# A change to a kernel

A Trainium2 kernel in Tile for eight cores. Each change is traced through the code before it is run; then its result is given, and at the end why.

## The inputs

From the reference program:

~~~python
D_MODEL = 1024
BATCH = 1
SEQ = 1024
DEPTH = 1
N_META = 16
DA_HEADS = 8
DA_HEAD_DIM = 64
DA_VDIM = 2 * DA_HEAD_DIM
DA_WIDTH = DA_HEADS * DA_VDIM
RET_HEADS = 4
RET_QK_DIM = D_MODEL // RET_HEADS
RET_V_DIM = 2 * D_MODEL // RET_HEADS
RET_WIDTH = RET_HEADS * RET_V_DIM
RET_CHUNK = 128
Q_BLOCK = 128
D_FF = 4 * D_MODEL
NORM_EPS = 1e-6
SPLITS = (
    DA_HEADS * 2 * DA_HEAD_DIM,
    DA_HEADS * 2 * DA_HEAD_DIM,
    DA_WIDTH,
    RET_HEADS * RET_QK_DIM,
    RET_HEADS * RET_QK_DIM,
    RET_WIDTH,
    RET_WIDTH,
    D_MODEL,
    D_MODEL,
)
D_IN = sum(SPLITS)
SPLIT_POINTS = tuple(int(c) for c in np.cumsum(SPLITS)[:-1])
kernel_name = "hybrid_diffattn_retention_gated_block"
_drawn_inputs = setup_float32
def setup_float32(seed: int = 0) -> dict:
    key = jax.random.key(0)
    ks = jax.random.split(key, 20)
    f = jnp.float32
    nrm = lambda k, shape, s: jax.random.normal(k, shape, f) * s
    return {
        "x": nrm(ks[0], (BATCH, SEQ, D_MODEL), 1.0),
        "meta_tokens": nrm(ks[1], (N_META, D_MODEL), 1.0),
        "norm_mix_g": 1.0 + nrm(ks[2], (DEPTH, D_MODEL), 0.02),
        "w_in": nrm(ks[3], (DEPTH, D_MODEL, D_IN), D_MODEL ** -0.5),
        "da_lambda_q1": nrm(ks[4], (DEPTH, DA_HEAD_DIM), 0.1),
        "da_lambda_k1": nrm(ks[5], (DEPTH, DA_HEAD_DIM), 0.1),
        "da_lambda_q2": nrm(ks[6], (DEPTH, DA_HEAD_DIM), 0.1),
        "da_lambda_k2": nrm(ks[7], (DEPTH, DA_HEAD_DIM), 0.1),
        "da_head_g": 1.0 + nrm(ks[8], (DEPTH, DA_VDIM), 0.02),
        "w_proj_da": nrm(ks[9], (DEPTH, DA_WIDTH, D_MODEL), DA_WIDTH ** -0.5),
        "w_proj_ret": nrm(ks[10], (DEPTH, RET_WIDTH, D_MODEL), RET_WIDTH ** -0.5),
        "w_out": nrm(ks[11], (DEPTH, D_MODEL, D_MODEL), D_MODEL ** -0.5),
        "norm_mlp_g": 1.0 + nrm(ks[12], (DEPTH, D_MODEL), 0.02),
        "w_up": nrm(ks[13], (DEPTH, D_MODEL, D_FF), D_MODEL ** -0.5),
        "w_down": nrm(ks[14], (DEPTH, D_FF, D_MODEL), D_FF ** -0.5),
        "final_norm_g": 1.0 + nrm(ks[15], (D_MODEL,), 0.02),
    }
def setup_float32(seed=0):
    import zlib
    import numpy as np
    out = dict(_drawn_inputs(seed))
    spreads = {}
    factors = {'norm_mix_g': 2.803,
     'da_lambda_k1': 4.238,
     'da_lambda_q2': 4.444,
     'da_head_g': 6.464,
     'norm_mlp_g': 3.403,
     'final_norm_g': 2.849}
    for name, (base, spread) in spreads.items():
        noise = np.random.default_rng([zlib.crc32(name.encode()), seed]).standard_normal(out[name].shape)
        drawn = base * np.exp(spread * noise) if base else spread * noise
        out[name] = __import__('jax').numpy.asarray(drawn.astype(out[name].dtype))
    for name, factor in factors.items():
        out[name] = (out[name] * factor).astype(out[name].dtype)
    return out
def setup_inputs():
    return {k: jnp.asarray(v).astype(jnp.bfloat16) for k, v in setup_float32(0).items()}
~~~

## The kernel

This version passes the check below.

~~~python
import numpy as np
import ml_dtypes
import concourse.bass as bass
from concourse import mybir
F32 = mybir.dt.float32
BF16 = mybir.dt.bfloat16
ACTF = mybir.ActivationFunctionType
ALU = mybir.AluOpType
AX = mybir.AxisListType
EPS = 1e-6
KB = 1024
P = 128
def input_shard_spec():
    return {}
def _tables():
    ident = np.eye(P, dtype=np.float32)
    q = np.arange(P)[:, None]
    k = np.arange(P)[None, :]
    maskneg = np.where(k <= q, 0.0, -1e30).astype(np.float32)
    mask01 = np.where(k >= q, 1.0, 0.0).astype(np.float32)
    ones = np.ones((P, P), np.float32)
    cmat = np.concatenate([ident, maskneg, mask01, ones], axis=1).astype(ml_dtypes.bfloat16)
    lg = np.log(1.0 - 2.0 ** (-5.0 - np.arange(4, dtype=np.float64)))
    core = np.zeros((8, P, 2), np.float32)
    alib = np.zeros((8, 2, 1040), np.float32)
    kpos = np.concatenate([np.arange(16, 1040), np.arange(16)])
    for c in range(8):
        core[c, :, 0] = lg[c // 2]
        core[c, :, 1] = -lg[c // 2]
        slope = 2.0 ** (-(c + 1.0))
        alib[c, 0] = slope * (kpos // 16) * 16
        alib[c, 1] = slope * (kpos % 16)
    return cmat, core, alib.astype(ml_dtypes.bfloat16)
def kernel(tc, ins, outs):
    nc = tc.nc
    out = outs[0]
    groups = [list(range(8))]
    cmat_np, core_np, alib_np = _tables()
    cmat_d = nc.inline_tensor(cmat_np, name="cmat")
    core_d = nc.inline_tensor(core_np, name="corec")
    alib_d = nc.inline_tensor(alib_np, name="alibc")
    x = ins["x"][0]
    w_in = ins["w_in"][0].rearrange("(ko p) c -> p ko c", p=P)
    with (
        tc.sbuf_pool(name="big", bufs=1) as big,
        tc.sbuf_pool(name="mid", bufs=1) as mid,
        tc.sbuf_pool(name="sb", bufs=1) as sb,
        tc.sbuf_pool(name="st", bufs=4) as st,
        tc.psum_pool(name="pmm", bufs=2) as pmm,
        tc.psum_pool(name="psc", bufs=2) as psc,
        tc.psum_pool(name="ptr", bufs=1) as ptr,
        tc.psum_pool(name="psm", bufs=1) as psm,
        tc.manual_schedule(engines={mybir.EngineType.SP, mybir.EngineType.PE, mybir.EngineType.Activation, mybir.EngineType.DVE}),
    ):
        def bt(name, shape, off_kb, dt=BF16):
            return big.tile(shape, dt, name=name, tag=name, offset=int(off_kb * KB))
        def mt(name, shape, off_b, dt=BF16):
            return mid.tile(shape, dt, name=name, tag=name, offset=off_b)
        pid = nc.sync.partition_id()
        xt = [bt(f"xt{rb}", [P, 1024], 16 + 2 * rb) for rb in range(9)]
        def load_x(rb):
            if rb < 8:
                nc.sync.dma_start(out=xt[rb][:], in_=x[rb * P:(rb + 1) * P, :])
            else:
                nc.sync.dma_start(out=xt[rb][:16], in_=ins["meta_tokens"][:, :])
        cm = sb.tile([P, 4 * P], BF16, name="cm")
        nc.sync.dma_start(out=cm[:], in_=cmat_d[:, :])
        ident, maskneg, mask01, ones = (cm[:, i * P:(i + 1) * P] for i in range(4))
        gmix = sb.tile([P, 8], BF16, name="gmix")
        load_x(0)
        nc.sync.dma_start(out=gmix[:], in_=ins["norm_mix_g"][0].rearrange("(ko p) -> p ko", p=P))
        wv = bt("wv", [P, 8, 384], 80)
        wqa = bt("wqa", [P, 8, 128], 86)
        wka = bt("wka", [P, 8, 128], 88)
        wqr = bt("wqr", [P, 8, 256], 90)
        wkr = bt("wkr", [P, 8, 256], 94)
        wgr = bt("wgr", [P, 8, 256], 98)
        pidx = pid
        nc.sync.dma_start(out=wv[:, :, 0:128], in_=w_in[:, :, bass.ds(pidx * 128 + 2048, 128)])
        nc.sync.dma_start(out=wv[:, :, 128:384], in_=w_in[:, :, bass.ds(pidx * 256 + 5120, 256)])
        for rb in range(1, 4):
            load_x(rb)
        nc.sync.dma_start(out=wqa[:], in_=w_in[:, :, bass.ds(pidx * 128, 128)])
        nc.sync.dma_start(out=wka[:], in_=w_in[:, :, bass.ds(pidx * 128 + 1024, 128)])
        load_x(8)
        for rb in range(4, 8):
            load_x(rb)
        cc = sb.tile([P, 2], F32, name="cc")
        nc.sync.dma_start(out=cc[:], in_=core_d[bass.ds(pidx, 1), :, :].rearrange("o p c -> (o p) c"))
        uT = [bt("uT0", [P, 8, 512], 102), bt("uT1", [P, 8, 512], 110)]
        uTm = bt("uTm", [P, 8, 16], 118)
        qa = [bt(f"qa{c}", [66, 1024], 118.5 + 2 * c) for c in range(2)]
        ka = [bt(f"ka{c}", [66, 1040], 122.5 + 2.5 * c) for c in range(2)]
        qr = bt("qr", [P, 2, 1024], 128)
        kr = bt("kr", [P, 2, 1040], 132)
        v = [bt(f"v{i}", [P, 384], 136.25 + 0.75 * i) for i in range(9)]
        for c in range(2):
            nc.sync.dma_start(out=ka[c][64:66, :], in_=alib_d[bass.ds(pidx, 1), :, :].rearrange("o a k -> (o a) k"))
            nc.gpsimd.memset(qa[c][64:66, :], 1.0)
        lmt = sb.tile([P, 4, 64], BF16, name="lmt")
        for i, n in enumerate(("da_lambda_q1", "da_lambda_k1", "da_lambda_q2", "da_lambda_k2")):
            nc.sync.dma_start(out=lmt[:, i, :], in_=ins[n][0:1, :].broadcast_to([P, 64]))
        hg = sb.tile([P, 1], BF16, name="hg")
        nc.sync.dma_start(out=hg[:], in_=ins["da_head_g"][0].rearrange("(p o) -> p o", o=1))
        nc.sync.dma_start(out=wqr[:], in_=w_in[:, :, bass.ds((pidx >> 1) * 256 + 3072, 256)])
        nc.sync.dma_start(out=wkr[:], in_=w_in[:, :, bass.ds((pidx >> 1) * 256 + 4096, 256)])
        nc.sync.dma_start(out=wgr[:], in_=w_in[:, :, bass.ds(pidx * 256 + 7168, 256)])
        pos = mt("pos", [P, 1040], 0, F32)
        nc.gpsimd.iota(pos[:, 0:1024], [[1, 1024]], base=0, channel_multiplier=0, allow_small_or_imprecise_dtypes=True)
        nc.gpsimd.iota(pos[:, 1024:1040], [[1, 16]], base=-16, channel_multiplier=0, allow_small_or_imprecise_dtypes=True)
        half = sb.tile([P, 8], F32, name="half")
        nc.vector.memset(half[:], -0.5)
        def rsqrt(dst, src, n, w):
            nc.gpsimd.tensor_tensor(dst, src, half[:n, 0:w], ALU.pow)
        op = {}
        xs = {}
        def norm(key, xin, n, tile):
            junk = sb.tile([P, 1024], BF16, name="junk", tag="junk", bufs=1)
            ss = st.tile([P, 1], F32, name="ss")
            nc.scalar.activation(junk[:n], xin[:n], ACTF.Square, scale=1.0 / 32.0, accum_out=ss[:n])
            rs = st.tile([P, 1], F32, name="rs")
            nc.gpsimd.tensor_scalar(ss[:n], ss[:n], EPS, None, ALU.add)
            rsqrt(rs[:n], ss[:n], n, 1)
            nc.vector.tensor_scalar(tile[:n], xin[:n], rs[:n], None, ALU.mult)
            xs[key] = tile
        def flip(key, n, dst, pool, tag):
            pt = pool.tile([P, 8, P], BF16, name="ptp", tag=tag)
            for ko in range(8):
                nc.tensor.transpose(pt[:, ko, :n], xs[key][:n, ko * P:(ko + 1) * P], ident[:n, :n])
            nc.vector.tensor_tensor(dst, pt[:, :, :n], gmix[:, :, None].broadcast_to([P, 8, n]), ALU.mult)
        def ucol(rb):
            return (lambda ko: uTm[:, ko, :]) if rb == 8 else (lambda ko: uT[rb // 4][:, ko, (rb % 4) * P:(rb % 4 + 1) * P])
        def vproj(rb):
            n = 16 if rb == 8 else P
            u = ucol(rb)
            ps = pmm.tile([P, 512], F32, name="ps", tag="mm")
            for ko in range(8):
                nc.tensor.matmul(ps[:n, 0:384], u(ko), wv[:, ko, :], start=ko == 0, stop=ko == 7)
            nc.scalar.activation(v[rb][:n], ps[:n, 0:384], ACTF.Copy)
        def qk_da(w, dst, sc, c):
            ps = pmm.tile([P, 512], F32, name="ps", tag="mm")
            for ko in range(8):
                nc.tensor.matmul(ps[:], w[:, ko, :], uT[c][:, ko, :], start=ko == 0, stop=ko == 7)
            for j in range(2):
                nc.scalar.activation(dst[j][0:64, c * 512:(c + 1) * 512], ps[64 * j:64 * j + 64, :], ACTF.Copy, scale=sc)
        def k_meta():
            ps = pmm.tile([P, 512], F32, name="ps", tag="mm")
            for ko in range(8):
                nc.tensor.matmul(ps[:, 0:16], wka[:, ko, :], uTm[:, ko, :], start=ko == 0, stop=ko == 7)
            for j in range(2):
                nc.scalar.activation(ka[j][0:64, 1024:1040], ps[64 * j:64 * j + 64, 0:16], ACTF.Copy)
        for rb in range(8):
            op[f"A{rb}"] = lambda rb=rb: norm(rb, xt[rb], P, bt(f"xs{rb % 2}", [P, 1024], 43 + 2 * (rb % 2)))
            op[f"B{rb}"] = lambda rb=rb: flip(rb, P, uT[rb // 4][:, :, (rb % 4) * P:(rb % 4 + 1) * P], *((psc, "sc") if rb < 4 else (ptr, "tr")))
        op["A8"] = lambda: norm(8, xt[8], 16, sb.tile([P, 1024], BF16, name="xs", tag="xs"))
        op["B8"] = lambda: flip(8, 16, uTm[:], ptr, "tr")
        for rb in range(9):
            op[f"V{rb}"] = lambda rb=rb: vproj(rb)
        for c in range(2):
            op[f"Q{c}"] = lambda c=c: qk_da(wqa, qa, 0.125, c)
            op[f"K{c}"] = lambda c=c: qk_da(wka, ka, 1.0, c)
        op["Km"] = k_meta
        tabs = {}
        def decay():
            tq = bt("tq", [P, 1024], 34, F32)
            tk = bt("tk", [P, 1040], 38, F32)
            nc.scalar.activation(tq[:], pos[:, 0:1024], ACTF.Exp, scale=cc[:, 0:1])
            nc.scalar.activation(tk[:], pos[:], ACTF.Exp, scale=cc[:, 1:2])
            tabs["q"], tabs["k"] = tq, tk
        op["T"] = decay
        wgt = [bt("wga", [P, 8, 1024], 48), bt("wgb", [P, 8, 1024], 64)]
        for g in range(2):
            nc.sync.dma_start(out=wgt[g][:], in_=w_in[:, :, 9216 + g * 1024:10240 + g * 1024])
        xo = sb.tile([P, 1024], BF16, name="xo")
        nc.sync.dma_start(out=xo[:], in_=x[bass.ds(pid * P, P), :])
        wpa = bt("wpa", [P, 8, 1024], 0)
        nc.sync.dma_start(out=wpa[:], in_=ins["w_proj_da"][0].rearrange("(ko p) c -> p ko c", p=P))
        wpr = [bt(f"wpr{g}", [P, 8, 1024], 16 + 16 * g) for g in range(2)]
        def load_wpr(g):
            nc.sync.dma_start(out=wpr[g][:], in_=ins["w_proj_ret"][0].rearrange("(ko p) c -> p ko c", p=P)[:, 8 * g:8 * g + 8, :])
        load_wpr(0)
        gmlp = sb.tile([P, 8], BF16, name="gmlp")
        nc.sync.dma_start(out=gmlp[:], in_=ins["norm_mlp_g"][0].rearrange("(ko p) -> p ko", p=P))
        fgb = sb.tile([P, 1024], BF16, name="fgb")
        nc.sync.dma_start(out=fgb[:], in_=ins["final_norm_g"].rearrange("(o c) -> o c", o=1).broadcast_to([P, 1024]))
        lpr = sb.tile([P, 2, 64], F32, name="lpr")
        nc.vector.tensor_tensor(lpr[:], lmt[:, 0:4:2, :], lmt[:, 1:4:2, :], ALU.mult)
        lsum = sb.tile([P, 2], F32, name="lsum")
        nc.vector.tensor_reduce(lsum[:], lpr[:], AX.X, ALU.add)
        lex = sb.tile([P, 2], F32, name="lex")
        nc.scalar.activation(lex[:], lsum[:], ACTF.Exp)
        nlam = sb.tile([P, 1], F32, name="nlam")
        nc.vector.scalar_tensor_tensor(nlam[:], lex[:, 1:2], -0.2, lex[:, 0:1], ALU.add, ALU.subtract)
        gs = sb.tile([P, 1], F32, name="gs")
        nc.vector.tensor_scalar(gs[:], hg[:], 0.8, None, ALU.mult)
        send_a = sb.tile([P, 8, P], BF16, name="send_a")
        recv_a = sb.tile([P, 8, P], BF16, name="recv_a")
        at = {}
        def scores(i):
            n = 128 * (i + 1)
            w = n + 16
            e = [mt(f"e{c}{i % 2}", [P, 1040], 2080 * (2 * c + i % 2)) for c in range(2)]
            s2 = st.tile([P, 2], F32, name="s2")
            for c in range(2):
                sc = psc.tile([P, 1024], F32, name="sc", tag="sc")
                q = qa[c][:, i * P:(i + 1) * P]
                hi = min(w, 1024)
                for a in range(0, hi, 512):
                    b = min(a + 512, n)
                    last = n <= a + 512
                    if b > a:
                        nc.tensor.matmul(sc[:, a:b], q, ka[c][:, a:b], start=True, stop=not last)
                    if last and a < n:
                        nc.tensor.matmul(sc[:, n - P:n], ident, maskneg, start=False, stop=True)
                    if n < 1024 and a <= n < a + 512:
                        nc.tensor.matmul(sc[:, n:w], q, ka[c][:, 1024:1040], start=True, stop=True)
                nm = st.tile([P, 2], F32, name="nm")
                nc.vector.tensor_reduce(nm[:, 0:1], sc[:, 0:hi], AX.X, ALU.max, negate=True)
                if n == 1024:
                    sm = psm.tile([P, 16], F32, name="sm", tag="sm")
                    nc.tensor.matmul(sm[:], q, ka[c][:, 1024:1040], start=True, stop=True)
                    nc.vector.tensor_reduce(nm[:, 1:2], sm[:], AX.X, ALU.max, negate=True)
                    nc.vector.tensor_tensor(nm[:, 0:1], nm[:, 0:1], nm[:, 1:2], ALU.min)
                    sp = st.tile([P, 2], F32, name="sp")
                    nc.scalar.activation(e[c][:, 0:1024], sc[:], ACTF.Exp, bias=nm[:, 0:1], accum_out=sp[:, 0:1])
                    nc.scalar.activation(e[c][:, 1024:1040], sm[:], ACTF.Exp, bias=nm[:, 0:1], accum_out=sp[:, 1:2])
                    nc.vector.tensor_tensor(s2[:, c:c + 1], sp[:, 0:1], sp[:, 1:2], ALU.add)
                else:
                    nc.scalar.activation(e[c][:, 0:w], sc[:, 0:w], ACTF.Exp, bias=nm[:, 0:1], accum_out=s2[:, c:c + 1])
            at[i] = [e, s2]
        def combine(i):
            e, s2 = at[i]
            w = 128 * (i + 1) + 16
            r2 = st.tile([P, 2], F32, name="r2")
            nc.vector.reciprocal(r2[:], s2[:])
            cf = st.tile([P, 1], F32, name="cf")
            nc.vector.scalar_tensor_tensor(cf[:], s2[:, 0:1], nlam[:], r2[:, 1:2], ALU.mult, ALU.mult)
            nc.vector.scalar_tensor_tensor(e[0][:, 0:w], e[1][:, 0:w], cf[:], e[0][:, 0:w], ALU.mult, ALU.add)
            at[i] = [e, r2]
        def a_flip(i):
            e, r2 = at[i]
            n = 128 * (i + 1)
            pt = ptr.tile([P, 8, P], BF16, name="pt", tag="tr")
            for j in range(i + 1):
                nc.tensor.transpose(pt[:, j, :], e[0][:, j * P:(j + 1) * P], ident)
            aT = mt(f"aT{i % 2}", [P, 9, P], 8320 + 2304 * (i % 2))
            nc.scalar.activation(aT[:, 0:i + 1, :], pt[:, 0:i + 1, :], ACTF.Copy)
            pm = psm.tile([16, P], BF16, name="pm", tag="sm")
            nc.tensor.transpose(pm[:], e[0][:, n:n + 16], ident)
            nc.vector.tensor_copy(aT[0:16, 8, :], pm[:])
            at[i] = [aT, r2]
        def a_out(i):
            aT, r2 = at[i]
            po = psm.tile([P, P], F32, name="po", tag="sm")
            for j in range(i + 1):
                nc.tensor.matmul(po[:], aT[:, j, :], v[j][:, 0:P], start=j == 0, stop=False)
            nc.tensor.matmul(po[:], aT[0:16, 8, :], v[8][0:16, 0:P], start=False, stop=True)
            jk = sb.tile([P, P], BF16, name="jk", tag="jk", bufs=2)
            so = st.tile([P, 1], F32, name="so")
            nc.scalar.activation(jk[:], po[:], ACTF.Square, scale=r2[:, 0:1], accum_out=so[:])
            ro = st.tile([P, 2], F32, name="ro")
            nc.gpsimd.tensor_scalar(ro[:, 0:1], so[:], 1.0 / 128.0, EPS, ALU.mult, ALU.add)
            rsqrt(ro[:, 1:2], ro[:, 0:1], P, 1)
            yb = sb.tile([P, P], BF16, name="yb", tag="yb", bufs=2)
            nc.vector.tensor_scalar(yb[:], po[:], ro[:, 1:2], r2[:, 0:1], ALU.mult, ALU.mult)
            at[i] = yb
        def a_send(i):
            py = psm.tile([P, P], BF16, name="py", tag="sm")
            nc.tensor.transpose(py[:], at[i][:], ident)
            nc.scalar.activation(send_a[:, i, :], py[:], ACTF.Copy, scale=gs[:])
        for i in range(8):
            for t, f in zip("smtoy", (scores, combine, a_flip, a_out, a_send)):
                op[f"{t}{i}"] = lambda i=i, f=f: f(i)
        sg = sb.tile([P, 2, 1024], BF16, name="sg", tag="sg")
        def ret_proj(w, dst, tab, c, d):
            ps = pmm.tile([P, 512], F32, name="ps", tag="mm")
            for ko in range(8):
                nc.tensor.matmul(ps[:], w[:, ko, d * P:(d + 1) * P], uT[c][:, ko, :], start=ko == 0, stop=ko == 7)
            nc.vector.tensor_tensor(dst[:, d, c * 512:(c + 1) * 512], ps[:], tabs[tab][:, c * 512:(c + 1) * 512], ALU.mult)
        def kr_meta():
            for d in range(2):
                ps = pmm.tile([P, 512], F32, name="ps", tag="mm")
                for ko in range(8):
                    nc.tensor.matmul(ps[:, 0:16], wkr[:, ko, d * P:(d + 1) * P], uTm[:, ko, :], start=ko == 0, stop=ko == 7)
                nc.vector.tensor_tensor(kr[:, d, 1024:1040], ps[:, 0:16], tabs["k"][:, 1024:1040], ALU.mult)
        def gr_proj(c, d):
            ps = pmm.tile([P, 512], F32, name="ps", tag="mm")
            for ko in range(8):
                nc.tensor.matmul(ps[:], wgr[:, ko, d * P:(d + 1) * P], uT[c][:, ko, :], start=ko == 0, stop=ko == 7)
            th = sb.tile([P, 512], F32, name="th", tag="th", bufs=2)
            nc.scalar.activation(th[:], ps[:], ACTF.Tanh, scale=0.5)
            nc.vector.scalar_tensor_tensor(sg[:, d, c * 512:(c + 1) * 512], th[:], 1.0, ps[:], ALU.add, ALU.mult)
        for c in range(2):
            for d in range(2):
                op[f"q{c}{d}"] = lambda c=c, d=d: ret_proj(wqr, qr, "q", c, d)
                op[f"k{c}{d}"] = lambda c=c, d=d: ret_proj(wkr, kr, "k", c, d)
                op[f"g{c}{d}"] = lambda c=c, d=d: gr_proj(c, d)
        op["km"] = kr_meta
        wup_d = ins["w_up"][0].rearrange("(ko p) c -> p ko c", p=P)
        wup = {}
        def load_up(g):
            wup[g] = bt(f"up{g}", [P, 8, 1024], 80 + 16 * g)
            nc.sync.dma_start(out=wup[g][:], in_=wup_d[:, :, g * 1024:(g + 1) * 1024])
        def a2a(send, recv):
            with tc.collective(replica_groups=groups, shared_outs=[recv[:]], sems=1) as cx:
                inc = cx.remote_dma_broadcast_einops(recv[:], send[:], remote_sem=cx.sems[0], rearrange="R P S F -> S P R F")
                cx.wait_inc(cx.sems[0], inc, acquire=[recv[:]])
        op["L"] = lambda: (load_wpr(1), load_up(0), load_up(1), load_up(2))
        op["CA"] = lambda: a2a(send_a, recv_a)
        send_r = sb.tile([P, 8, 258], BF16, name="send_r", tag="send_r")
        recv_r = sb.tile([P, 8, 258], BF16, name="recv_r")
        rt = {}
        units = [(c, kb) for c in range(2) for kb in [8] + list(range(4 * c + 4))]
        def ret_s(u):
            c, kb = units[u]
            if kb == 8:
                rt["o", c] = psc.tile([P, 2, 512], F32, name="po2", tag="sc")
            kp = 16 if kb == 8 else P
            c0 = 0 if kb == 8 else max(0, kb * P - c * 512)
            ps = pmm.tile([P, 512], F32, name="ps", tag="mm")
            for d in range(2):
                nc.tensor.matmul(ps[:kp, c0:512], kr[:, d, kb * P:kb * P + kp], qr[:, d, c * 512 + c0:(c + 1) * 512], start=d == 0, stop=d == 1)
            pT = mt(f"pT{u % 4}", [P, 512], 12928 + 1024 * (u % 4))
            f0 = c0
            if kb != 8 and kb >= 4 * c:
                nc.vector.scalar_tensor_tensor(pT[:, c0:c0 + P], ps[:, c0:c0 + P], 1.0 / 16.0, mask01, ALU.mult, ALU.mult)
                f0 = c0 + P
            if f0 < 512:
                if f0 == 0 and u % 2:
                    nc.vector.tensor_scalar(pT[:kp, f0:512], ps[:kp, f0:512], 1.0 / 16.0, None, ALU.mult)
                else:
                    nc.scalar.activation(pT[:kp, f0:512], ps[:kp, f0:512], ACTF.Copy, scale=1.0 / 16.0)
            rt[u] = pT, kp, c0
        def ret_o(u):
            c, kb = units[u]
            pT, kp, c0 = rt[u]
            for e_ in range(2):
                nc.tensor.matmul(rt["o", c][:, e_, c0:512], v[kb][:kp, P + e_ * P:2 * P + e_ * P], pT[:kp, c0:512], start=kb == 8, stop=kb == 4 * c + 3)
        def ret_y(c):
            po2 = rt["o", c]
            osq = sb.tile([P, 2, 512], BF16, name="osq", tag="mT")
            for a in range(2):
                b = 1 - a
                nc.scalar.activation(osq[:, a, :], po2[:, a, :], ACTF.Square)
                nc.vector.tensor_tensor(
                    send_r[:, 4 * c:4 * c + 4, b * P:(b + 1) * P],
                    po2[:, b, :].rearrange("p (s r) -> p s r", s=4),
                    sg[:, b, c * 512:(c + 1) * 512].rearrange("p (s r) -> p s r", s=4), ALU.mult)
            rt["q", c] = osq
        def ret_z(c):
            osq = rt["q", c]
            ps2 = psm.tile([P, 4], F32, name="ps2", tag="sm")
            for j in range(4):
                for e_ in range(2):
                    nc.tensor.matmul(ps2[:, j:j + 1], osq[:, e_, j * P:(j + 1) * P], ones[:, 0:1], start=e_ == 0, stop=e_ == 1)
            nc.vector.tensor_copy(send_r[:, 4 * c:4 * c + 4, 256], ps2[:, 0:4])
            nc.vector.tensor_tensor(send_r[:, 4 * c:4 * c + 4, 257], ps2[:, 0:4], send_r[:, 4 * c:4 * c + 4, 256], ALU.subtract)
        for u in range(len(units)):
            op[f"r{u}"] = lambda u=u: ret_s(u)
            op[f"w{u}"] = lambda u=u: ret_o(u)
        for c in range(2):
            op[f"Y{c}"] = lambda c=c: ret_y(c)
            op[f"Z{c}"] = lambda c=c: ret_z(c)
        op["CR"] = lambda: a2a(send_r, recv_r)
        uo = sb.tile([P, 8, P], BF16, name="uo", tag="uo")
        tg = {}
        def gate(g):
            tg[g] = mt(f"tg{g}", [P, 8, P], 8320 + 2304 * g)
            pg = psc.tile([P, 8, P], F32, name="pg", tag="sc")
            for cb in range(8):
                for ko in range(8):
                    nc.tensor.matmul(pg[:, cb, :], wgt[g][:, ko, cb * P:(cb + 1) * P], uo[:, ko, :], start=ko == 0, stop=ko == 7)
                if cb % 4 == 3:
                    hs = slice(cb - 3, cb + 1)
                    nc.scalar.activation(tg[g][:, hs, :], pg[:, hs, :], ACTF.Tanh, scale=0.5)
        op["XA"] = lambda: norm("o", xo, P, sb.tile([P, 1024], BF16, name="xs", tag="xs"))
        op["XB"] = lambda: flip("o", P, uo[:], ptr, "tr")
        op["G0"] = lambda: gate(0)
        op["G1"] = lambda: gate(1)
        plan = """
            A0 A1 B0 A2 B1 V0 A3 B2 V1 A8 B3 V2 A4 V3 T Q0 B8 K0 V8 Km
            A5 B4 s0 V4 A6 B5 m0 V5 t0 s1 A7 B6 o0 V6 m1 t1 y0 B7 s2 o1 V7 m2 t2 y1 s3 o2
            Q1 m3 t3 y2 K1 o3 s4 y3
            q00 m4 q01 t4 s5 k00 o4 k01 m5 y4 t5 s6 q10 o5 q11 km m6 y5 t6 s7 k10 o6 k11 m7 y6 t7 L
            g00 o7 g01 XA y7 CA g10 XB g11
            r0 r1 w0 r2 w1 r3 w2 r4 w3 r5 w4 Y0 r6 w5 r7 Z0 w6 r8 w7 r9 w8 r10 w9 r11 w10 r12 w11 r13 w12 w13 Y1
            G0 Z1 CR G1
        """
        for t in plan.split():
            op[t]()
        wo = bt("wo", [P, 8, 1024], 48)
        nc.sync.dma_start(out=wo[:], in_=ins["w_out"][0].rearrange("(ko p) c -> p ko c", p=P))
        load_up(3)
        wdn_d = ins["w_down"][0].rearrange("(ko p) c -> p ko c", p=P)
        wdn = [bt(f"dn{g}", [P, 8, 1024], o) for g, o in enumerate((64, 0, 16, 32))]
        for g in range(4):
            nc.sync.dma_start(out=wdn[g][:], in_=wdn_d[:, 8 * g:8 * g + 8, :])
        rr = st.tile([P, 8], F32, name="rr")
        nc.vector.tensor_reduce(rr[:, 0:4], recv_r[:, :, 256:258].rearrange("p (h s) c -> p h s c", s=2), AX.XY, ALU.add)
        nc.vector.tensor_scalar(rr[:, 0:4], rr[:, 0:4], 4.0 / 512.0, 4.0 * EPS, ALU.mult, ALU.add)
        rsqrt(rr[:, 4:8], rr[:, 0:4], P, 4)
        dg = sb.tile([P, 4, P], BF16, name="dg")
        for h in range(4):
            nc.vector.tensor_scalar(dg[:, h, :], ident, rr[:, 4 + h:5 + h], None, ALU.mult)
        prb = pmm.tile([P, 4, P], F32, name="prb", tag="mm")
        yr = sb.tile([P, 8, 2, P], BF16, name="yr", tag="sg")
        g1 = mt("g1", [P, 8, P], 12928, F32)
        pa = psc.tile([P, 8, P], F32, name="pa", tag="sc")
        for cb in range(8):
            for h in range(8):
                nc.tensor.matmul(pa[:, cb, :], wpa[:, h, cb * P:(cb + 1) * P], recv_a[:, h, :], start=h == 0, stop=h == 7)
            if cb == 3:
                nc.tensor.matmul(prb[:].rearrange("p a b -> p (a b)"), ones, dg[:].rearrange("p a b -> p (a b)"), start=True, stop=True)
                for h in range(4):
                    nc.vector.tensor_tensor(
                        yr[:, 2 * h:2 * h + 2, :, :].rearrange("p s e r -> p (s e) r"),
                        recv_r[:, 2 * h:2 * h + 2, 0:256].rearrange("p s (e r) -> p s e r", e=2),
                        prb[:, h, None, None, :].broadcast_to([P, 2, 2, P]), ALU.mult)
        for h in range(2):
            nc.vector.scalar_tensor_tensor(g1[:, 4 * h:4 * h + 4, :], tg[0][:, 4 * h:4 * h + 4, :], 1.0, pa[:, 4 * h:4 * h + 4, :], ALU.add, ALU.mult)
        mT = sb.tile([P, 8, P], BF16, name="mT", tag="mT")
        pr = psc.tile([P, 8, P], F32, name="pr", tag="sc")
        for cb in range(8):
            for k in range(16):
                nc.tensor.matmul(pr[:, cb, :], wpr[k // 8][:, k % 8, cb * P:(cb + 1) * P], yr[:, k // 2, k % 2, :], start=k == 0, stop=k == 15)
            if cb % 4 == 3:
                hs = slice(cb - 3, cb + 1)
                g2 = sb.tile([P, 4, P], F32, name="g2", tag="th", bufs=2)
                nc.vector.scalar_tensor_tensor(g2[:], tg[1][:, hs, :], 1.0, pr[:, hs, :], ALU.add, ALU.mult)
                nc.vector.tensor_tensor(mT[:, hs, :], g1[:, hs, :], g2[:], ALU.add)
        h2 = sb.tile([P, 1024], F32, name="h2", tag="send_r")
        hb = sb.tile([P, 1024], BF16, name="hb", tag="xs")
        u2 = sb.tile([P, 8, P], BF16, name="u2", tag="uo")
        hT = mt("hT", [P, 32, P], 0)
        ph = psc.tile([P, 2, 512], F32, name="ph", tag="sc")
        for kk in range(2):
            for n in range(2):
                cs = slice(n * 512, (n + 1) * 512)
                for k in range(4 * kk, 4 * kk + 4):
                    nc.tensor.matmul(ph[:, n, :], mT[:, k, :], wo[:, k, cs], start=k == 0, stop=k == 7)
                if kk:
                    nc.vector.scalar_tensor_tensor(hb[:, cs], ph[:, n, :], 0.5, xo[:, cs], ALU.mult, ALU.add)
        pu = [pmm.tile([P, 512], F32, name="ps", tag="mm") for _ in range(2)]
        def up(f, ps, kos):
            for j in range(4):
                fb = 4 * f + j
                for ko in kos:
                    nc.tensor.matmul(ps[:, j * P:(j + 1) * P], wup[fb // 8][:, ko, (fb % 8) * P:(fb % 8 + 1) * P], u2[:, ko, :], start=ko == 0 and j == 0, stop=ko == 7 and j == 3)
        def relu2(f, ps):
            rl = sb.tile([P, 512], F32, name="rl", tag="th", bufs=2)
            nc.scalar.activation(rl[:], ps[:], ACTF.Relu)
            nc.vector.tensor_tensor(hT[:, 4 * f:4 * f + 4, :].rearrange("p a r -> p (a r)"), rl[:], rl[:], ALU.mult)
        for n in range(2):
            pt = ptr.tile([P, 4, P], BF16, name="pt", tag="tr") if n == 0 else psm.tile([P, 4, P], BF16, name="pt1", tag="sm")
            hs = slice(4 * n, 4 * n + 4)
            if n:
                for f in range(2):
                    up(f, pu[f], range(4))
            for k in range(4):
                nc.tensor.transpose(pt[:, k, :], hb[:, (4 * n + k) * P:(4 * n + k + 1) * P], ident)
            nc.vector.tensor_tensor(u2[:, hs, :], pt[:], gmlp[:, hs, None].broadcast_to([P, 4, P]), ALU.mult)
        for n in range(2):
            cs = slice(n * 512, (n + 1) * 512)
            nc.vector.scalar_tensor_tensor(h2[:, cs], ph[:, n, :], 0.5, xo[:, cs], ALU.mult, ALU.add)
        for f in range(8):
            if f < 2:
                up(f, pu[f], range(4, 8))
                relu2(f, pu[f])
            else:
                ps = pmm.tile([P, 512], F32, name="ps", tag="mm")
                up(f, ps, range(8))
                relu2(f, ps)
        junk = sb.tile([P, 1024], BF16, name="junk", tag="junk", bufs=1)
        ss = st.tile([P, 1], F32, name="ss")
        nc.scalar.activation(junk[:], h2[:], ACTF.Square, scale=1.0 / 32.0, accum_out=ss[:])
        rs2 = sb.tile([P, 1], F32, name="rs2")
        nc.vector.tensor_scalar(rs2[:], ss[:], EPS, None, ALU.add)
        nc.vector.reciprocal(rs2[:], rs2[:])
        pd = psc.tile([P, 2, 512], F32, name="pd", tag="sc")
        y = sb.tile([P, 1024], F32, name="y", tag="sg")
        yf = sb.tile([P, 1024], F32, name="yf", tag="th2")
        ob = sb.tile([P, 1024], BF16, name="ob", tag="xs")
        s3 = st.tile([P, 2], F32, name="s3")
        for n in range(2):
            cs = slice(n * 512, (n + 1) * 512)
            for fb in range(32):
                nc.tensor.matmul(pd[:, n, :], hT[:, fb, :], wdn[fb // 8][:, fb % 8, cs], start=fb == 0, stop=fb == 31)
            nc.vector.scalar_tensor_tensor(y[:, cs], pd[:, n, :], rs2[:], h2[:, cs], ALU.mult, ALU.add)
            junk = sb.tile([P, 1024], BF16, name="junk", tag="junk", bufs=1)
            nc.scalar.activation(junk[:, cs], y[:, cs], ACTF.Square, scale=1.0 / 32.0, accum_out=s3[:, n:n + 1])
            nc.vector.tensor_tensor(yf[:, cs], y[:, cs], fgb[:, cs], ALU.mult)
        r3 = st.tile([P, 2], F32, name="r3")
        nc.gpsimd.tensor_tensor(r3[:, 0:1], s3[:, 0:1], s3[:, 1:2], ALU.add)
        nc.gpsimd.tensor_scalar(r3[:, 0:1], r3[:, 0:1], EPS, None, ALU.add)
        rsqrt(r3[:, 1:2], r3[:, 0:1], P, 1)
        nc.vector.tensor_scalar(ob[:, 0:640], yf[:, 0:640], r3[:, 1:2], None, ALU.mult)
        nc.scalar.activation(ob[:, 640:1024], yf[:, 640:1024], ACTF.Copy, scale=r3[:, 1:2])
        every = bt("every", [P, 8, 1024], 80)
        with tc.collective(replica_groups=groups, shared_outs=[every[:]], sems=1) as c3:
            inc = c3.remote_dma_broadcast_einops(every[:], ob[:], remote_sem=c3.sems[0], repeat="R P F -> S P R F")
            c3.wait_inc(c3.sems[0], inc, acquire=[every[:]])
        nc.sync.dma_start(out=out[0].rearrange("(r p) f -> p r f", p=P), in_=every[:])
~~~

## The check

Each version is built for the chip and then run in the instruction-level simulator with its race detector on. The run must end, and the outputs must be finite and agree with the reference within bounds. A version can fail by a data race, a semaphore race, a deadlock, NaN or inf, wrong values, a read of memory that it has not written, or a refusal by the build. The simulator fills memory that was never written with NaN and refuses most reads of bytes that still belong to an earlier tile. Tile gives a tile its slot at its first write; tiles of one tag take their slots in the order in which the code first writes them, while other ready work may be reordered; a deadlock over slots is found when the kernel is built.

## Change 1, to the kernel above

~~~diff
--- before.py
+++ after.py
@@ -68,6 +68,7 @@
         ident, maskneg, mask01, ones = (cm[:, i * P:(i + 1) * P] for i in range(4))
         gmix = sb.tile([P, 8], BF16, name="gmix")
         load_x(0)
+        load_x(1)
         nc.sync.dma_start(out=gmix[:], in_=ins["norm_mix_g"][0].rearrange("(ko p) -> p ko", p=P))
         wv = bt("wv", [P, 8, 384], 80)
         wqa = bt("wqa", [P, 8, 128], 86)
@@ -78,12 +79,12 @@
         pidx = pid
         nc.sync.dma_start(out=wv[:, :, 0:128], in_=w_in[:, :, bass.ds(pidx * 128 + 2048, 128)])
         nc.sync.dma_start(out=wv[:, :, 128:384], in_=w_in[:, :, bass.ds(pidx * 256 + 5120, 256)])
-        for rb in range(1, 4):
+        for rb in range(2, 6):
             load_x(rb)
         nc.sync.dma_start(out=wqa[:], in_=w_in[:, :, bass.ds(pidx * 128, 128)])
         nc.sync.dma_start(out=wka[:], in_=w_in[:, :, bass.ds(pidx * 128 + 1024, 128)])
         load_x(8)
-        for rb in range(4, 8):
+        for rb in range(6, 8):
             load_x(rb)
         cc = sb.tile([P, 2], F32, name="cc")
         nc.sync.dma_start(out=cc[:], in_=core_d[bass.ds(pidx, 1), :, :].rearrange("o p c -> (o p) c"))
@@ -114,15 +115,19 @@
             nc.gpsimd.tensor_tensor(dst, src, half[:n, 0:w], ALU.pow)
         op = {}
         xs = {}
-        def norm(key, xin, n, tile):
+        def rstd(dst, src, n, w):
+            nc.gpsimd.tensor_scalar(dst, src, EPS, None, ALU.add)
+            rsqrt(dst, dst, n, w)
+        def norm_sq(key, n):
             junk = sb.tile([P, 1024], BF16, name="junk", tag="junk", bufs=1)
             ss = st.tile([P, 1], F32, name="ss")
-            nc.scalar.activation(junk[:n], xin[:n], ACTF.Square, scale=1.0 / 32.0, accum_out=ss[:n])
+            nc.scalar.activation(junk[:n], xs[key][:n], ACTF.Square, scale=1.0 / 32.0, accum_out=ss[:n])
             rs = st.tile([P, 1], F32, name="rs")
-            nc.gpsimd.tensor_scalar(ss[:n], ss[:n], EPS, None, ALU.add)
-            rsqrt(rs[:n], ss[:n], n, 1)
-            nc.vector.tensor_scalar(tile[:n], xin[:n], rs[:n], None, ALU.mult)
-            xs[key] = tile
+            rstd(rs[:n], ss[:n], n, 1)
+            xs["r", key] = rs
+        def norm_mul(key, n, dst):
+            nc.vector.tensor_scalar(dst[:n], xs[key][:n], xs["r", key][:n], None, ALU.mult)
+            xs[key] = dst
         def flip(key, n, dst, pool, tag):
             pt = pool.tile([P, 8, P], BF16, name="ptp", tag=tag)
             for ko in range(8):
@@ -150,9 +155,13 @@
             for j in range(2):
                 nc.scalar.activation(ka[j][0:64, 1024:1040], ps[64 * j:64 * j + 64, 0:16], ACTF.Copy)
         for rb in range(8):
-            op[f"A{rb}"] = lambda rb=rb: norm(rb, xt[rb], P, bt(f"xs{rb % 2}", [P, 1024], 43 + 2 * (rb % 2)))
-            op[f"B{rb}"] = lambda rb=rb: flip(rb, P, uT[rb // 4][:, :, (rb % 4) * P:(rb % 4 + 1) * P], *((psc, "sc") if rb < 4 else (ptr, "tr")))
-        op["A8"] = lambda: norm(8, xt[8], 16, sb.tile([P, 1024], BF16, name="xs", tag="xs"))
+            xs[rb] = xt[rb]
+            op[f"A{rb}"] = lambda rb=rb: norm_sq(rb, P)
+            op[f"N{rb}"] = lambda rb=rb: norm_mul(rb, P, xt[rb])
+            op[f"B{rb}"] = lambda rb=rb: flip(rb, P, uT[rb // 4][:, :, (rb % 4) * P:(rb % 4 + 1) * P], psc, "sc")
+        xs[8] = xt[8]
+        op["A8"] = lambda: norm_sq(8, 16)
+        op["N8"] = lambda: norm_mul(8, 16, xt[8])
         op["B8"] = lambda: flip(8, 16, uTm[:], ptr, "tr")
         for rb in range(9):
             op[f"V{rb}"] = lambda rb=rb: vproj(rb)
@@ -183,16 +192,18 @@
         nc.sync.dma_start(out=gmlp[:], in_=ins["norm_mlp_g"][0].rearrange("(ko p) -> p ko", p=P))
         fgb = sb.tile([P, 1024], BF16, name="fgb")
         nc.sync.dma_start(out=fgb[:], in_=ins["final_norm_g"].rearrange("(o c) -> o c", o=1).broadcast_to([P, 1024]))
-        lpr = sb.tile([P, 2, 64], F32, name="lpr")
-        nc.vector.tensor_tensor(lpr[:], lmt[:, 0:4:2, :], lmt[:, 1:4:2, :], ALU.mult)
-        lsum = sb.tile([P, 2], F32, name="lsum")
-        nc.vector.tensor_reduce(lsum[:], lpr[:], AX.X, ALU.add)
-        lex = sb.tile([P, 2], F32, name="lex")
-        nc.scalar.activation(lex[:], lsum[:], ACTF.Exp)
         nlam = sb.tile([P, 1], F32, name="nlam")
-        nc.vector.scalar_tensor_tensor(nlam[:], lex[:, 1:2], -0.2, lex[:, 0:1], ALU.add, ALU.subtract)
         gs = sb.tile([P, 1], F32, name="gs")
-        nc.vector.tensor_scalar(gs[:], hg[:], 0.8, None, ALU.mult)
+        def lam_op():
+            lpr = sb.tile([P, 2, 64], F32, name="lpr")
+            nc.vector.tensor_tensor(lpr[:], lmt[:, 0:4:2, :], lmt[:, 1:4:2, :], ALU.mult)
+            lsum = sb.tile([P, 2], F32, name="lsum")
+            nc.vector.tensor_reduce(lsum[:], lpr[:], AX.X, ALU.add)
+            lex = sb.tile([P, 2], F32, name="lex")
+            nc.scalar.activation(lex[:], lsum[:], ACTF.Exp)
+            nc.vector.scalar_tensor_tensor(nlam[:], lex[:, 1:2], -0.2, lex[:, 0:1], ALU.add, ALU.subtract)
+            nc.vector.tensor_scalar(gs[:], hg[:], 0.8, None, ALU.mult)
+        op["LM"] = lam_op
         send_a = sb.tile([P, 8, P], BF16, name="send_a")
         recv_a = sb.tile([P, 8, P], BF16, name="recv_a")
         at = {}
@@ -231,8 +242,9 @@
         def combine(i):
             e, s2 = at[i]
             w = 128 * (i + 1) + 16
-            r2 = st.tile([P, 2], F32, name="r2")
-            nc.vector.reciprocal(r2[:], s2[:])
+            r2 = st.tile([P, 3], F32, name="r2")
+            nc.vector.reciprocal(r2[:, 0:2], s2[:])
+            nc.vector.tensor_scalar(r2[:, 2:3], r2[:, 0:1], 128.0 ** -0.5, None, ALU.mult)
             cf = st.tile([P, 1], F32, name="cf")
             nc.vector.scalar_tensor_tensor(cf[:], s2[:, 0:1], nlam[:], r2[:, 1:2], ALU.mult, ALU.mult)
             nc.vector.scalar_tensor_tensor(e[0][:, 0:w], e[1][:, 0:w], cf[:], e[0][:, 0:w], ALU.mult, ALU.add)
@@ -257,10 +269,9 @@
             nc.tensor.matmul(po[:], aT[0:16, 8, :], v[8][0:16, 0:P], start=False, stop=True)
             jk = sb.tile([P, P], BF16, name="jk", tag="jk", bufs=2)
             so = st.tile([P, 1], F32, name="so")
-            nc.scalar.activation(jk[:], po[:], ACTF.Square, scale=r2[:, 0:1], accum_out=so[:])
+            nc.scalar.activation(jk[:], po[:], ACTF.Square, scale=r2[:, 2:3], accum_out=so[:])
             ro = st.tile([P, 2], F32, name="ro")
-            nc.gpsimd.tensor_scalar(ro[:, 0:1], so[:], 1.0 / 128.0, EPS, ALU.mult, ALU.add)
-            rsqrt(ro[:, 1:2], ro[:, 0:1], P, 1)
+            rstd(ro[:, 1:2], so[:], P, 1)
             yb = sb.tile([P, P], BF16, name="yb", tag="yb", bufs=2)
             nc.vector.tensor_scalar(yb[:], po[:], ro[:, 1:2], r2[:, 0:1], ALU.mult, ALU.mult)
             at[i] = yb
@@ -373,16 +384,16 @@
                 if cb % 4 == 3:
                     hs = slice(cb - 3, cb + 1)
                     nc.scalar.activation(tg[g][:, hs, :], pg[:, hs, :], ACTF.Tanh, scale=0.5)
-        op["XA"] = lambda: norm("o", xo, P, sb.tile([P, 1024], BF16, name="xs", tag="xs"))
+        xs["o"] = xo
+        op["XA"] = lambda: norm_sq("o", P)
+        op["XN"] = lambda: norm_mul("o", P, sb.tile([P, 1024], BF16, name="xs", tag="xs"))
         op["XB"] = lambda: flip("o", P, uo[:], ptr, "tr")
         op["G0"] = lambda: gate(0)
         op["G1"] = lambda: gate(1)
         plan = """
-            A0 A1 B0 A2 B1 V0 A3 B2 V1 A8 B3 V2 A4 V3 T Q0 B8 K0 V8 Km
-            A5 B4 s0 V4 A6 B5 m0 V5 t0 s1 A7 B6 o0 V6 m1 t1 y0 B7 s2 o1 V7 m2 t2 y1 s3 o2
-            Q1 m3 t3 y2 K1 o3 s4 y3
-            q00 m4 q01 t4 s5 k00 o4 k01 m5 y4 t5 s6 q10 o5 q11 km m6 y5 t6 s7 k10 o6 k11 m7 y6 t7 L
-            g00 o7 g01 XA y7 CA g10 XB g11
+            A0 A1 N0 B0 N1 A2 B1 A3 V0 N2 B2 V1 N3 A4 B3 V2 A8 N4 A5 V3 B4 N8 N5 A6 Q0 B5 N6 A7 K0 B8 B6 N7 V8 LM Km B7
+            s0 V4 m0 s1 V5 t0 m1 o0 s2 V6 y0 t1 m2 V7 o1 s3 Q1 y1 t2 m3 K1 T o2 q00 s4 y2 t3 k00 m4 o3 q01 s5 y3 t4 k01 m5 o4 q10 s6
+            y4 t5 k10 m6 o5 q11 s7 y5 t6 k11 XA m7 o6 km g00 XN y6 t7 g01 o7 XB g10 y7 CA g11 L
             r0 r1 w0 r2 w1 r3 w2 r4 w3 r5 w4 Y0 r6 w5 r7 Z0 w6 r8 w7 r9 w8 r10 w9 r11 w10 r12 w11 r13 w12 w13 Y1
             G0 Z1 CR G1
         """
@@ -491,8 +502,7 @@
             nc.vector.tensor_tensor(yf[:, cs], y[:, cs], fgb[:, cs], ALU.mult)
         r3 = st.tile([P, 2], F32, name="r3")
         nc.gpsimd.tensor_tensor(r3[:, 0:1], s3[:, 0:1], s3[:, 1:2], ALU.add)
-        nc.gpsimd.tensor_scalar(r3[:, 0:1], r3[:, 0:1], EPS, None, ALU.add)
-        rsqrt(r3[:, 1:2], r3[:, 0:1], P, 1)
+        rstd(r3[:, 1:2], r3[:, 0:1], P, 1)
         nc.vector.tensor_scalar(ob[:, 0:640], yf[:, 0:640], r3[:, 1:2], None, ALU.mult)
         nc.scalar.activation(ob[:, 640:1024], yf[:, 640:1024], ACTF.Copy, scale=r3[:, 1:2])
         every = bt("every", [P, 8, 1024], 80)
~~~

### Trace

1. The diff, hunk by hunk.
   - `load_x(1)` moves ahead of `gmix`; blocks 2 to 5 precede `wqa`, and 6 and 7 follow `load_x(8)`. SP order over `xt0..8` (16 to 34 KiB of `big`).
   - `norm` splits into `norm_sq` (ACT Square, Pool add and pow through `rstd`) and `norm_mul` (DVE). Tags `junk`, `ss`, `rs`.
   - `N{rb}` writes `xt[rb]` in place; `xs0`/`xs1` at 43 and 45 KiB go. All `B0..B7` use `psc` tag `sc`.
   - The lambda block becomes `LM`.
   - `r2` grows to `[P, 3]`; `a_out` uses `r2[:, 2:3]` and `rstd`.
   - `XA` splits into `XA` and `XN`.
   - The plan is rewritten: `T` moves from before `s0` to after `K1`, and `L` from before `g00` to after `g11`.
   - The tail uses `rstd` for `r3`.

2. Loads. Each `xt` is still loaded once: 0, 1, 2..5, 8, 6, 7. `load_wpr(0)` writes 16 to 32 KiB over `xt0..7`, and is traced on SP before any plan operation. It must therefore wait for accesses traced later: A, N and the transposes of B. None of those operations needs a later SP instruction: `wqa`, `wka`, `gmix`, `lmt`, `wv` and `alib_d` are all queued earlier. Only `gmlp` and `fgb` follow, and the plan does not read them. SP stalling there harms nothing. This also shows that a release must count accessors traced after the overlapping writer.

3. In-place norm. `norm_mul(rb, P, xt[rb])` reads and writes the same access pattern, bf16, with the scalar `xs["r", key]`. Does any op read it unscaled afterwards? `A{rb}` precedes `N{rb}` in the plan, and `B{rb}` follows: `A0 A1 N0 B0 N1 A2 B1`, later `A4 B3 V2 A8 N4`, last `A7 K0 B8 B6 N7 V8 LM Km B7`. Key 8: `A8 ... N8 ... B8`. The Square's read orders the DVE write through tile tracking. At most three `rs` tiles wait for their N (A4, A8, then A5 after N4), under four buffers.

4. `rstd(rs, ss)`: Pool `tensor_scalar` into `rs`, then pow of `rs` onto `rs`, both SBUF. The two Pool operations use the same partitions, so each core rereads its own share, and the tile dependency stands between them. Legal operands.

5. PSUM. `ptp` in `sc` is 8·128·2 = 2048 bytes against a 4096-byte slot for `[P,1024]` F32. Banks: `pmm` 2, `psc` 4, `ptr` 1, `psm` 1, total 8. The B tiles alternate over two slots, each drained by the DVE multiply in the same op.

6. `LM` stands before `m0`, the first reader of `nlam`, and before `y0`, the first reader of `gs`. The tiles were created outside the function, so the names resolve.

7. `r2`: columns 0 and 1 by reciprocal, column 2 = r/√128. Square with that scale sums (po·r)²/128, the mean, and `rstd` adds EPS. The same value as the former `1.0 / 128.0, EPS` form.

8. Attention order. `s0 V4 m0 s1 V5 t0 m1 o0 s2`: `t0` reads `e00` before `s2` reuses it. `t1` precedes `s3`; `t2` precedes `s4`. `aT0`: `o0` precedes `t2`. `s4` needs columns from 512 up: `Q1` and `K1` precede it. `V0..V8` precede their `o` users. No cycle among these.

9. The moved `T`. It reads `pos`: `nc.scalar.activation(tq[:], pos[:, 0:1024], ACTF.Exp, scale=cc[:, 0:1])` and the same for `tk`. `pos = mt("pos", [P, 1040], 0, F32)` occupies bytes 0 to 4160 of `mid`, written by the two iotas. What else lives there? `e = [mt(f"e{c}{i % 2}", [P, 1040], 2080 * (2 * c + i % 2)) ...]`: for i=0, c=0, `e00` occupies 0 to 2080; c=1, `e10` occupies 4160 to 6240. For i=1, `e01` occupies 2080 to 4160. So `e00` and `e01` cover `pos` exactly, while `e10` and `e11` do not touch it.

10. The old plan had `V3 T Q0 B8 ...` before `s0`, so both reads of `pos` were done before `e00` was first written. The new plan is `s0 V4 m0 s1 V5 ... s3 Q1 y1 t2 m3 K1 T`. The first write of `e00` is in `s0`: `nc.scalar.activation(e[c][:, 0:w], sc[:, 0:w], ACTF.Exp, ...)`, on ACT. It needs bytes 0 to 2080, which belong to `pos` until all accessors of `pos` are done, including T's two activations.

11. Could ACT run T first? `tc.manual_schedule(engines={... mybir.EngineType.Activation ...})` holds ACT to code order, and the Trainium skill states that the ScalarE queue is strict FIFO. T's reads stand behind s0's exp on that queue. The exp waits for `pos` to be released; the release waits for T; T waits behind the exp. The cycle does not depend on timing.

12. Could `e00` instead take the bytes early, leaving T to read foreign bytes? Step 2 argues against it: `load_wpr(0)` is traced before the reads of `xt` and yet must follow them, so slots are held for all accessors. An early takeover would otherwise appear as a read of another tile's data, a less likely form of the same fault.

13. Remaining places. `tq`/`tk` at 34 to 42.1 KiB: `xt8` ends at 34, no overlap. Their readers (`q`, `k`, `km`) precede `L`, which loads `wpr1` at 32 to 48. `T` precedes `q00`, the first reader of `tq`. `L` after `g11` waits for `wgr` and `uT`, whose readers are all earlier. `XN` takes `sb` tag `xs` first, and `hb` and `ob` follow. `r3` in place is ordinary.

14. Weighing. The one fault is the move of `T` behind `s0..s3` while `pos` shares bytes with `e00` and `e01`. It is certain on every schedule, and is met when slots are given at build time. The forecast is a deadlock over `mid`, with a read of another tile's data as the lesser alternative.

Verdict before the run: it deadlocks (chance of passing: 4 in 100).

### Result

The version deadlocked.

~~~text
concourse.bass_interp.DeadlockException: Deadlock detected!
Tile e00_460 (needed by I-469, InstActivation from kernel.py::240) is waiting for a slot of tag 'e00' (without tag= or offset=, a tile's tag is its name) of pool 'mid' (bufs=1); live tiles on the bytes of that tag's free slots: pos_188.
Tile sc_496 (needed by I-497, InstMatmult from kernel.py::223) is waiting for a slot of tag 'sc' (without tag= or offset=, a tile's tag is its name) of pool 'psc' (bufs=2); all of that tag's slots are held by sc_463, sc_470.
If the tiles on a line above must be live at the same time, raise bufs= for their tag or give some of them another tag.
If tiles on the same bytes must be live at the same time, give one of them other bytes, for example with offset= or a larger ring window.
Core 0, ins I-476, InstActivation from kernel.py::240 deadlocked waiting for instruction I-469, InstActivation from kernel.py::240 to start in instruction I-476
Core 0, ins I-486, InstActivation from kernel.py::144 deadlocked waiting for instruction I-476, InstActivation from kernel.py::240 to start in instruction I-486
Core 0, ins I-488, InstReciprocal from kernel.py::246 deadlocked waiting for instruction I-476, InstActivation from kernel.py::240 to complete in instruction I-488
Core 0, ins I-488, InstReciprocal from kernel.py::246 deadlocked waiting for instruction I-469, InstActivation from kernel.py::240 to complete in instruction I-488
Core 0, ins I-489, InstTensorScalarPtr from kernel.py::247 deadlocked waiting for instruction I-488, InstReciprocal from kernel.py::246 to complete in instruction I-489
Core 0, ins I-491, InstTensorScalarPtr from kernel.py::249 deadlocked waiting for instruction I-488, InstReciprocal from kernel.py::246 to complete in instruction I-491
Core 0, ins I-491, InstTensorScalarPtr from kernel.py::249 deadlocked waiting for instruction I-469, InstActivation from kernel.py::240 to complete in instruction I-491
[cut]
~~~

## Trying a fix

Steps 9 to 11 found this: `e00_460`, needed by I-469, waits on `pos_188`; `sc_496` waits behind it; the message is cut. A repair can give `pos` bytes free until `T`. 12928 to 17088 serve: `pT` and `g1` come after `T`, which keeps its new place.

~~~diff
--- before.py
+++ after.py
@@ -107,5 +107,5 @@
         nc.sync.dma_start(out=wkr[:], in_=w_in[:, :, bass.ds((pidx >> 1) * 256 + 4096, 256)])
         nc.sync.dma_start(out=wgr[:], in_=w_in[:, :, bass.ds(pidx * 256 + 7168, 256)])
-        pos = mt("pos", [P, 1040], 0, F32)
+        pos = mt("pos", [P, 1040], 12928, F32)
         nc.gpsimd.iota(pos[:, 0:1024], [[1, 1024]], base=0, channel_multiplier=0, allow_small_or_imprecise_dtypes=True)
         nc.gpsimd.iota(pos[:, 1024:1040], [[1, 16]], base=-16, channel_multiplier=0, allow_small_or_imprecise_dtypes=True)
~~~

The score tiles end at 8320 and the `aT` tiles at 12928, so none of them waits for `pos`; `r0` first writes `pT0` after `T`. The pool `mid` grows by 64 bytes, from 17024 to 17088, and all pools together come to roughly 203 of 208 KiB. The rest of the new plan keeps producers before readers. The remaining risk is a second fault that the early deadlock hid, such as one around the in-place norm or the later `L`. Chance of passing: 88 in 100.

The patched version passed the check.

The run confirms that `pos` was the only obstacle and that no second fault lay behind it; the patched version was not run on a chip. The patch cures the fault. It keeps the place of `T` and gives up 64 bytes of `mid`; the `pT` tiles and `g1` now wait for `T`, which precedes them in the code anyway. The hunks of the change were tested only together, so none is proven alone.

## Why change 1 failed

The deciding rule comes from Tile's handling of tiles placed by offset: where they overlap, the first writes keep program order, and each waits for the last use of the tiles written earlier on its bytes. When that last use stands behind the waiting write on an engine held to code order, neither can start. Before the change, `V3 T Q0` came ahead of `s0`, which protected the same offsets.

On a chip. The build stops while the instructions are being ordered, so no program exists and nothing reaches a chip.

The trace in hindsight. The forecast was right. Steps 9 to 11 decided it: the byte overlap, the new place of `T`, and the Activation order that closes the cycle.

One number is loose. Step 3 says "At most three `rs` tiles wait for their N". Run through the plan, at most two wait: A4 and A8 until N4, then A8 and A5. Its conclusion, under four buffers, stands. Step 2 says "Only `gmlp` and `fgb` follow"; the loads of `L` and of the tail also come later on that queue. No operation of the plan reads what they load, so the conclusion of step 2 stands too.

Step 12 left an early takeover open as a less likely form; the rule for overlapping tiles excludes it, and the message agrees, as e00 waits while `pos` stays live. The patched version settles, for the simulator only, the doubts on in-place `xt`, the split norm, the wider `r2` and the later `L`, since it keeps them all. It also keeps `T` after `K1`, so that place was harmless once `pos` had bytes of its own until then.

To carry over. When a plan string moves an operation, list the tiles whose last use it holds and every tile placed on those bytes by `offset`. If that last use can be reached only after the first write of the later tile, on one in-order engine or through a chain of waits over several, neither can proceed.
